# A change to a kernel

A Trainium2 kernel in raw Bass. Each change is traced through the code before it is run; then its result is given, and at the end why.

## The inputs

From the reference program:

~~~python
D_MODEL = 1024
BATCH = 1
SEQ = 512
DEPTH = 2
N_META = 16
CHUNK = 128
EPS = 1e-6
SSD_HEADS = 16
SSD_HEAD_DIM = 64
SSD_INNER = SSD_HEADS * SSD_HEAD_DIM
SSD_GROUPS = 4
SSD_STATE = 128
SSD_CONV = 4
SSD_XBC = SSD_INNER + 2 * SSD_GROUPS * SSD_STATE
RET_HEADS = 4
RET_QK_DIM = 256
RET_V_DIM = 256
RET_QK_WIDTH = RET_HEADS * RET_QK_DIM
RET_WIDTH = RET_HEADS * RET_V_DIM
SB_HEADS = 16
SB_HEAD_DIM = 64
SB_WIDTH = SB_HEADS * SB_HEAD_DIM
LRU_WIDTH = 1024
LRU_BLOCKS = 8
LRU_BLOCK = LRU_WIDTH // LRU_BLOCKS
LRU_CONV = 4
LRU_C = 8.0
FFN_DIM = 2816
FFN_CONV = 3
MIX0_IN = SSD_INNER + SSD_XBC + SSD_HEADS + 2 * RET_QK_WIDTH + 2 * RET_WIDTH
MIX0_OUT = SSD_INNER + RET_WIDTH
MIX1_IN = 3 * SB_WIDTH + 2 * LRU_WIDTH
MIX1_OUT = SB_WIDTH + LRU_WIDTH
kernel_name = 'hybrid_ssd_retention_stickbreak_rglru_block'
~~~

The reference program's inputs, by name, type and shape:

~~~text
x: float32 [1, 512, 1024]
meta_tokens: float32 [16, 1024]
l0_mix_norm: float32 [1024]
l0_w_in: float32 [1024, 7184]
l0_ssd_conv_w: float32 [4, 2048]
l0_ssd_conv_b: float32 [2048]
l0_ssd_dt_bias: float32 [16]
l0_ssd_a_log: float32 [16]
l0_ssd_d: float32 [16]
l0_ssd_norm: float32 [1024]
l0_ret_norm: float32 [1024]
l0_w_out: float32 [2048, 1024]
l0_ffn_norm: float32 [1024]
l0_ffn_w_in: float32 [1024, 5632]
l0_ffn_conv_w: float32 [3, 5632]
l0_ffn_conv_b: float32 [5632]
l0_ffn_w_out: float32 [2816, 1024]
l1_mix_norm: float32 [1024]
l1_w_in: float32 [1024, 5120]
l1_lru_conv_w: float32 [4, 1024]
l1_lru_conv_b: float32 [1024]
l1_lru_wa: float32 [8, 128, 128]
l1_lru_ba: float32 [1024]
l1_lru_wx: float32 [8, 128, 128]
l1_lru_bx: float32 [1024]
l1_lru_lambda: float32 [1024]
l1_w_out: float32 [2048, 1024]
l1_ffn_norm: float32 [1024]
l1_ffn_w_in: float32 [1024, 5632]
l1_ffn_conv_w: float32 [3, 5632]
l1_ffn_conv_b: float32 [5632]
l1_ffn_w_out: float32 [2816, 1024]
final_norm: float32 [1024]
~~~

## The kernel

This version passes the check below. Parts that the changes do not touch are left out, as marked.

~~~python
import concourse.bass as bass
from concourse import mybir
from contextlib import ExitStack
P = 128
D_MODEL, SEQ, N_META = 1024, 512, 16
T = SEQ + N_META
H2 = T // 2
KD = D_MODEL // P
EPS = 1e-6
SSD_HEADS, SSD_GROUPS, HEAD = 16, 4, 64
HPG = SSD_HEADS // SSD_GROUPS
RET_HEADS = 4
# ... lines 13 to 19 left out
SZ = [P, P, P, P, T - 4 * P]
WJ = [T - P * j for j in range(NT)]
OFF = [sum(WJ[:j]) for j in range(NT)]
CAUSAL = sum(WJ)
FULL = OFF[4]
PIECES = [(0, 0, 512, 0, 0, 0), (0, 512, 16, 1, 0, 512), (1, 128, 400, 1, 16, 528),
          (2, 256, 272, 2, 0, 928), (3, 384, 144, 2, 272, 1200), (4, 512, 16, 2, 416, 1344)]
BANKS = [(0, 512, 0), (1, 416, 512), (2, 416, 928)]
# ... lines 28 to 53 left out
def wait_count(eng, sem, n):
    if isinstance(n, int) and n <= 0:
        return
    eng.wait_ge(sem, n)
class Chain:
    def __init__(self, eng, sem):
        self.eng, self.sem, self.base, self.n = eng, sem, 0, 0
    def link(self, ins):
        ins.then_inc(self.sem, 1)
        self.n += 1
        self.eng.wait_ge(self.sem, self.base + self.n)
    def enter(self, i, lo, per):
        self.saved, self.per = self.base + self.n, per
        self.base, self.n = self.saved + per * (i - lo), 0
# ... lines 68 to 70 left out
def build(nc, x_h, vec_h, cst_h, dec_h, w_dt, w_ssd, w_ret, w_out0, w_fi0, w_fo0, w_l1, w_out1, w_fi1, w_fo1,
# ... lines 72 to 75 left out
    with ctx:
        def sb(name, shape, dt=f32, where=ctx):
            return where.enter_context(nc.sbuf_tensor(name, shape, dt))
        def sem(name):
            return ctx.enter_context(nc.semaphore(name))
# ... lines 81 to 99 left out
        with scope() as mix:
            yT = sb("yT", [P, 16, T], f32, mix)
            ub = sb("ub", [P, 2, 3 + T], f32, mix)
            qr, kr = sq, ub[:, :, 3:3 + T]
            vr = sb("vr", [P, 2, T], f32, mix)
            gr = sb("gr", [P, 2, T], f32, mix)
            with scope() as s1:
# ... lines 107 to 112 left out
                cbs = sb("cbs", [P, CAUSAL], f32, s1)
                dec = [sb(f"dec{s}", [P, CAUSAL], f32, s1) for s in range(2)]
# ... lines 115 to 123 left out
            with scope() as s2:
# ... lines 125 to 127 left out
                rk = sb("rk", [P, 2, T], f32, s2)
                rt = sb("rt", [P, T], f32, s2)
                v_tok = sb("v_tok", [P, NT, 256], f32, s2)
                sdec = sb("sdec", [P, CAUSAL], f32, s2)
# ... lines 132 to 136 left out
            with scope() as s3:
# ... lines 138 to 144 left out
                lbuf = sb("lbuf", [P, CAUSAL], f32, s3)
                spb = sb("spb", [P, CAUSAL], f32, s3)
                sp_hi = sb("sp_hi", [P, CAUSAL], f32r, s3)
                sp_lo = sb("sp_lo", [P, CAUSAL], f32r, s3)
                wts = [sb(f"wts{s}", [P, CAUSAL], f32, s3) for s in range(2)]
# ... lines 150 to 164 left out
        sp_ = ctx.enter_context(nc.psum_tensor("small", [P, 4, 512], f32))
# ... lines 166 to 172 left out
        raw_in = [sem(f"raw_in{s}") for s in range(2)]
        hi_done, lo_done, unit_done = sem("hi_done"), sem("lo_done"), sem("unit_done")
        pair_free = [sem(f"pair_free{s}") for s in range(2)]
        vec_in, const_in = sem("vec_in"), sem("const_in")
        h_in = [sem(f"h_in{c}") for c in range(KD // 2)]
        sq_done, acc_done, ssq_done, root_done = (sem(n) for n in ("sq_done", "acc_done", "ssq_done", "root_done"))
        rstd_done, nhi_done, nlo_done = sem("rstd_done"), sem("nhi_done"), sem("nlo_done")
        v_seq, a_seq, g_seq = sem("v_seq"), sem("a_seq"), sem("g_seq")
        yhi_done, ylo_done = sem("yhi_done"), sem("ylo_done")
        cg_done, cu_done, sg_done = sem("cg_done"), sem("cu_done"), sem("sg_done")
        hidf_done, hhi_done, hlo_done = sem("hidf_done"), sem("hhi_done"), sem("hlo_done")
        final_done, out_done = sem("final_done"), sem("out_done")
        dtl_done, aexp_done, cs_done, cs_out = (sem(n) for n in ("dtl_done", "aexp_done", "cs_done", "cs_out"))
        dtx_done, dtT_done, dtok_done, bc_in = sem("dtx_done"), sem("dtT_done"), sem("dtok_done"), sem("bc_in")
        conv_done, silu_done, txs_done, xstok_done, xdt_done = (
            sem(n) for n in ("conv_done", "silu_done", "txs_done", "xstok_done", "xdt_done"))
        tz_done, ztok_done, cb_done, cbs_done = (sem(n) for n in ("tz_done", "ztok_done", "cb_done", "cbs_done"))
        arg_done, e_done, es_done, m_done, y_done, ytok_done = (
            sem(n) for n in ("arg_done", "e_done", "es_done", "m_done", "y_done", "ytok_done"))
        yz_done, ysq_done, yrs_done, yn_done, tout_done, yout_done = (
            sem(n) for n in ("yz_done", "ysq_done", "yrs_done", "yn_done", "tout_done", "yout_done"))
        tab_in, rot_done, tv_done, vtok_done, sc_done, sdec_done = (
            sem(n) for n in ("tab_in", "rot_done", "tv_done", "vtok_done", "sc_done", "sdec_done"))
        o_done, mv_done, rrs_done, on_done, tro_done, yret_done, gs_done = (
            sem(n) for n in ("o_done", "mv_done", "rrs_done", "on_done", "tro_done", "yret_done", "gs_done"))
        gw_in = [sem(f"gw_in{s}") for s in range(2)]
        xc_done, gates_done, tri_done, la_done, lb_done, root1_done = (
            sem(n) for n in ("xc_done", "gates_done", "tri_done", "la_done", "lb_done", "root1_done"))
        z_done, l_done, spf_done, suf_done, w_done, pv_done, so_done = (
# ... lines 202 to 207 stand in the diff
        def _(sp):
            def unit(w, src, kt=KD):
                wait_count(sp, lo_done, w.v - 1)
                sp.dma_start(raw[w.par][:, 0:kt * P], src).then_inc(raw_in[w.par], 16)
            for c in range(KD // 2):
                sp.dma_start(hT[:, 2 * c:2 * c + 2, :], x_h[:, 2 * c:2 * c + 2, :]).then_inc(h_in[c], 16)
                if c == 0:
                    unit(At(0, 0, 0), w_dt[0])
            unit(At(0, 0, 1), w_ssd[0])
            for c in range(1, 6):
                unit(At(6, 0, W_SSD + c), w_ssd[c])
            with sp.Fori(1, SSD_GROUPS) as g:
                for c in range(6):
                    unit(At(6, g, W_SSD + c), w_ssd[6 * g + c])
            for c in range(8):
# ... lines 223 to 233 left out
            def l1_pair(i):
                for b in range(2):
                    for c in range(5):
                        if c == 4:
                            if isinstance(i, int):
# ... lines 239 to 253 left out
        def _(pe):
# ... lines 255 to 301 left out
            def mix_values(wt, val, width, dst, done):
                for i in range(NT):
                    for j in range(i + 1):
                        at = OFF[j] + P * (i - j)
                        ins = pe.matmul(dst(i), wt[0:SZ[j], at:at + SZ[i]], val(j), start=j == 0, stop=j == i)
# ... lines 307 to 320 left out
            def ssd_small(g, step):
                if step == 0:
                    pe.wait_ge(silu_done, g + 1)
                    wait_count(pe, yout_done, g)
                    to_tokens(xcv[:, 0:2, :], 0, txs_done)
                if step == 1:
                    pe.wait_ge(xstok_done, g + 1)
                    to_tokens(zc, 0, tz_done)
                if step == 2:
                    pe.wait_ge(ztok_done, g + 1)
                    causal([xcv[:, 2, :]], [xcv[:, 3, :]], cb_done)
                if step in (3, 4):
                    for h in ((0, 1) if step == 3 else (2, 3)):
                        pe.wait_ge(m_done, HPG * g + h + 1)
                        if h == 0:
                            pe.wait_ge(cbs_done, g + 1)
                        mix_values(dec[h % 2], lambda j: x_dt[0:SZ[j], j, HEAD * h:HEAD * (h + 1)], HEAD,
                                   lambda i: sp_[0:SZ[i], h, HEAD * i:HEAD * (i + 1)], y_done)
# ... lines 339 to 344 left out
            def ssd_stage(g):
                for c in range(6):
                    later = c == 0 and not (isinstance(g, int) and g < 2)
                    hgemm(At(6, g, W_SSD + c), At(6, g, T_SSD + c), after=ssd_back(g - 2) if later else None)
                    ssd_small(g - 1, c)
# ... lines 350 to 352 left out
            def ret_small(r, step):
# ... lines 354 to 357 left out
                if step == 1:
                    pe.wait_ge(vtok_done, r + 1)
                    pe.wait_ge(rot_done, 2 * (r + 1))
                    causal([rk[:, 0, :], rk[:, 1, :]], [rq[:, 0, :], rq[:, 1, :]], sc_done)
# ... lines 362 to 368 left out
            for c in range(8):
                hgemm(At(8, 0, W_RET + c), At(8, 0, T_RET + c),
                      after=ssd_back({0: SSD_GROUPS - 2, 6: SSD_GROUPS - 1}[c]) if c in (0, 6) else None)
                if c < 5:
                    ssd_small(SSD_GROUPS - 1, c)
# ... lines 374 to 384 left out
                def tile(i, s, first_pair):
                    for kh in range(per):
                        gemm(At(2 * per, i, wb + per * s + kh), At(2, i, tb + s), rhs_hi, rhs_lo, k0=kh * kt, kt=kt,
                             first=kh == 0, last=kh == per - 1, ready=ready if first_pair and s == 0 else None)
# ... lines 389 to 394 left out
                for s in range(2):
                    hgemm(At(2, 0, wb + s), At(2, 0, tb + s), ready=(nlo_done, KD * n) if s == 0 else None,
                          after=norm_behind(n) if s == 0 else None)
                with pe.Fori(1, KF) as i:
                    for s in range(2):
                        hgemm(At(2, i, wb + s), At(2, i, tb + s))
            project(W_OUT0 + KD, T_OUT0 + KD, y_hi, y_lo, KD, (ylo_done, KD), per=1)
            ffn_in(W_FI0, T_FI0, 1)
            project(W_FO0, T_FO0, hid_hi, hid_lo, KH, (hlo_done, 0))
            def scores(n, b, e):
                rows = slice(HEAD * e, HEAD * (e + 1))
                causal([ks[b][rows, :]], [qs[b][rows, :]], None, once=True)
                for j, _, _, bk, c0, _ in (PIECES[0], *PIECES[2:]):
                    ins = pe.matmul(sp_[0:SZ[j], bk, c0:c0 + SZ[j]], ident_b[0:SZ[j], 0:SZ[j]],
                                    never[0:SZ[j], 0:SZ[j]], start=False, stop=True, skip_group_check=True)
# ... lines 410 to 415 stand in the diff
                        if lo >= q0 + w:
                            continue
                        lhs = neg_r[0:SZ[j], 0, 0:SZ[j]] if jj == j else neg_r[0:SZ[jj], 1, 0:SZ[j]]
                        at = OFF[jj] + lo - P * jj
                        for part in (sp_hi, sp_lo):
                            ins = pe.matmul(sp_[0:SZ[j], bk, c0 + lo - q0:c0 + w], lhs,
                                            part[0:SZ[jj], at:at + q0 + w - lo], start=False, stop=True,
                                            skip_group_check=True)
                ins.then_inc(suf_done, 1)
# ... lines 425 to 432 stand in the diff
                pe.wait_ge(so_done, 2 * n + 2)
                for i in range(NT):
                    dst = sp_[:, 3, P * i:P * (i + 1)] if i < 4 else sp_[:, 1, 32:32 + SZ[4]]
                    ins = pe.transpose(dst, so_tok[0:SZ[i], i, :], ident[0:SZ[i], 0:SZ[i]])
                ins.then_inc(tso_done, 1)
            def gates(n, b, half_n):
                pe.wait_ge(xc_done, n + 1)
                pe.wait_ge(gw_in[b], 16 * (half_n + 1))
                for gate, (b0, b1, c1) in enumerate(((0, 1, 0), (2, 1, 16))):
                    pe.matmul(sp_[:, b0, 0:512], gw[b][:, gate * P:(gate + 1) * P], xc[:, 0:512],
                              start=True, stop=True)
                    ins = pe.matmul(sp_[:, b1, c1:c1 + 16], gw[b][:, gate * P:(gate + 1) * P], xc[:, 512:T],
                                    start=True, stop=True)
                ins.then_inc(gates_done, 1)
            def v_out(n):
# ... lines 448 to 454 left out
            def l1_small(i, b, unit, half):
                n = 2 * i + b
                before = not (isinstance(n, int) and n == 0)
# ... lines 458 to 503 left out
        def _(act):
            ch = Chain(act, a_seq)
            def split_hi(w, kt=KD):
                act.wait_ge(raw_in[w.par], 16 * (w.half + 1))
                wait_count(act, unit_done, w.v - 1)
                act.activation(whi[w.par][:, 0:kt * P], raw[w.par][:, 0:kt * P], ACT.Copy).then_inc(hi_done, 1)
                act.wait_ge(hi_done, w.v + 1)
            def gained(n, m):
                act.activation(hn_hi[:, m, :], hT[:, m, :], ACT.Copy, scale=pcol(NORMS[n], m)).then_inc(nhi_done, 1)
# ... lines 513 to 546 left out
            def ssd_small(g, step):
                if step == 0:
                    act.wait_ge(pair_free[(T_SSD + 5) % 2], (T_SSD + 5) // 2 + 1 + 3 * g)
                    act.activation(zc[:, 1, :], zc[:, 1, :], ACT.Silu).then_inc(silu_done, 1)
                if step == 1:
                    act.wait_ge(txs_done, g + 1)
                    wait_count(act, ytok_done, HPG * g)
                    act.activation(xs_tok[:, 0:4, :].rearrange("p (b i) c -> p b (i c)", b=2), sp_[:, 0:2, :], ACT.Copy)
                    act.activation(xs_tok[0:SZ[4], 4, :], sp_[0:SZ[4], 2, 0:256], ACT.Copy).then_inc(xstok_done, 1)
                    for h in range(2):
                        decay(g, h)
                if step == 2:
                    act.wait_ge(tz_done, g + 1)
                    wait_count(act, yz_done, g)
                    act.activation(z_tok[:, 0:4, :].rearrange("p (b i) c -> p b (i c)", b=2), sp_[:, 0:2, :], ACT.Copy)
                    act.activation(z_tok[0:SZ[4], 4, :], sp_[0:SZ[4], 2, 0:256], ACT.Copy).then_inc(ztok_done, 1)
                if step == 3:
                    act.wait_ge(cb_done, g + 1)
                    for b, n, at in BANKS:
                        act.activation(cbs[:, at:at + n], sp_[:, b, 0:n], ACT.Copy)
                    act.activation(cbs[0:SZ[4], FULL:CAUSAL], sp_[0:SZ[4], 2, 416:432], ACT.Copy).then_inc(cbs_done, 1)
                if step == 4:
                    for h in range(2, 4):
                        decay(g, h)
                if step == 5:
                    act.wait_ge(yz_done, g + 1)
                    wait_count(act, yrs_done, g)
                    for i in range(NT):
                        ins = act.activation(x_dt[0:SZ[i], i, :], y_tok[0:SZ[i], i, :], ACT.Square,
                                             accum_out=ssq_tok[0:SZ[i], i:i + 1])
                    ins.then_inc(ysq_done, 1)
                if step == 6:
                    act.wait_ge(tout_done, g + 1)
                    for c in range(2):
                        act.activation(yT[:, 2 * g + c, 0:512], sp_[:, 2 * c, :], ACT.Copy, scale=pcol("ssd_norm", 2 * g + c))
                        ins = act.activation(yT[:, 2 * g + c, 512:T], sp_[:, 2 * c + 1, 0:16], ACT.Copy,
                                             scale=pcol("ssd_norm", 2 * g + c))
                    ins.then_inc(yout_done, 1)
            def decay(g, h):
                act.wait_ge(arg_done, HPG * g + h + 1)
                e = dec[h % 2]
                act.activation(e[:, 0:FULL], e[:, 0:FULL], ACT.Exp)
                act.activation(e[0:SZ[4], FULL:CAUSAL], e[0:SZ[4], FULL:CAUSAL], ACT.Exp).then_inc(e_done, 1)
# ... lines 590 to 598 left out
            def ssd_stage(g):
                for c in range(6):
                    split_hi(At(6, g, W_SSD + c + 1))
                    ssd_small(g - 1, c)
                    if c == 0 and not (isinstance(g, int) and g < 2):
                        ssd_small(g - 2, 6)
# ... lines 605 to 615 left out
            def ret_small(r, step):
                if step == 1:
                    act.wait_ge(tv_done, r + 1)
                    wait_count(act, o_done, r)
                    act.activation(v_tok[:, 0:4, :].rearrange("p (b i) c -> p b (i c)", b=2), sp_[:, 0:2, :], ACT.Copy)
                    act.activation(v_tok[0:SZ[4], 4, :], sp_[0:SZ[4], 2, 0:256], ACT.Copy).then_inc(vtok_done, 1)
            for c in range(8):
                split_hi(At(8, 0, W_RET + c + 1))
                if c < 6:
                    ssd_small(SSD_GROUPS - 1, c)
                if c in (0, 6):
                    ssd_small({0: SSD_GROUPS - 2, 6: SSD_GROUPS - 1}[c], 6)
# ... lines 628 to 644 left out
            def y_part(dst, tiles, wb):
                for k, y in enumerate(tiles):
                    act.activation(dst[:, k, :], yT[:, y, :], ACT.Copy).then_inc(yhi_done, 1)
# ... lines 648 to 658 left out
                def tile(i, s, m, last=False):
                    if per == 1 and not last:
                        split_hi(At(2, i, wb + s + 2))
                    if per == 2 and (following or not last):
                        split_hi(At(4, i, wb + 2 * s + 2), KD if last else kt)
                    if per == 2 and not last:
                        split_hi(At(4, i, wb + 2 * s + 3), kt)
                    t = At(2, i, tb + s)
                    act.wait_ge(pair_free[t.par], t.half + 1)
                    square(n, m, s)
                    if following:
                        gained(n, m)
# ... lines 671 to 677 left out
            def ffn_in(wb, tb, L):
# ... lines 679 to 681 left out
                def hid(i):
                    act.wait_ge(hidf_done, KF * L + i)
                    act.activation(hid_hi[:, i - 1, :], hidf[:], ACT.Copy).then_inc(hhi_done, 1)
# ... lines 685 to 702 left out
            project(W_FO0, T_FO0, KH, 2)
            root(2)
            act.wait_ge(spl_done, 1)
            ch.link(act.activation(nspt[:], pcol("lru_lam", 0, 8), ACT.Abs))
            ch.link(act.activation(nspt[:], nspt[:], ACT.Exp, scale=-1.0))
            act.activation(nspt[:], nspt[:], ACT.Ln, bias=1.0).then_inc(spl_ln, 1)
            act.wait_ge(spl_done, 2)
            def soft(n, e):
                act.wait_ge(z_done, 2 * n + e + 1)
                for b, w, at in BANKS:
                    act.activation(lbuf[:, at:at + w], sp_[:, b, 0:w], ACT.Abs)
                ch.link(act.activation(lbuf[0:SZ[4], FULL:CAUSAL], sp_[0:SZ[4], 2, 416:432], ACT.Abs))
                act.activation(lbuf[:, 0:FULL], lbuf[:, 0:FULL], ACT.Exp, scale=-1.0)
                ch.link(act.activation(lbuf[0:SZ[4], FULL:CAUSAL], lbuf[0:SZ[4], FULL:CAUSAL], ACT.Exp, scale=-1.0))
                for b, w, at in BANKS:
# ... lines 718 to 723 stand in the diff
                act.wait_ge(suf_done, 2 * n + e + 1)
                wait_count(act, pv_done, 2 * n + e - 1)
                for b, w, at in BANKS:
                    act.activation(wts[e][:, at:at + w], sp_[:, b, 0:w], ACT.Exp)
                act.activation(wts[e][0:SZ[4], FULL:CAUSAL], sp_[0:SZ[4], 2, 416:432], ACT.Exp).then_inc(w_done, 1)
            def l1_gates(n):
                act.wait_ge(gates_done, n + 1)
                wait_count(act, ylru_done, n)
                for dst, gate, (b0, b1, c1) in ((tr, 0, (0, 1, 0)), (ti, 1, (2, 1, 16))):
                    act.activation(dst[:, 0:512], sp_[:, b0, 0:512], ACT.Tanh, scale=0.5, bias=hb_col(gate, n))
                    ins = act.activation(dst[:, 512:T], sp_[:, b1, c1:c1 + 16], ACT.Tanh, scale=0.5,
                                         bias=hb_col(gate, n))
                ins.then_inc(tri_done, 1)
                act.wait_ge(tri_done, n + 1)
                act.activation(lt[:], tr, ACT.Tanh, scale=nsp_col(n), bias=nsp_col(n))
                act.activation(la[:], tr, ACT.Exp, scale=nsp_col(n), bias=nsp_col(n)).then_inc(la_done, 1)
                act.wait_ge(gu_done, n + 1)
                act.activation(ge[:], ge[:], ACT.Tanh, scale=GELU_C).then_inc(gth_done, 1)
            def l1_v(n):
# ... lines 743 to 749 stand in the diff
                ins.then_inc(svtok_done, 1)
            def l1_heads_out(n, following=True):
                act.wait_ge(tso_done, n + 1)
                act.activation(yT[:, n, 0:512], sp_[:, 3, :], ACT.Copy)
                if following:
                    act.wait_ge(gates_done, n + 2)
                act.activation(yT[:, n, 512:T], sp_[:, 1, 32:48], ACT.Copy).then_inc(ysb_done, 1)
            def hb_col(gate, n):
                return hb[:, gate, bass.ds(n, 1)]
            def nsp_col(n):
                return nsp[:, bass.ds(n, 1)]
            for c in range(5):
                split_hi(At(10, 0, W_L1 + c + 1))
            def l1_block(i, b, early=False):
                n = 2 * i + b
                def split(c):
                    split_hi(At(10, i, W_L1 + 5 * (b + 1) + c))
                before = not (isinstance(n, int) and n == 0)
# ... lines 768 to 791 left out
            with act.Fori(1, 3) as i:
                ch.enter(i, 1, 8)
# ... lines 794 to 812 left out
        def _(ve):
            ch = Chain(ve, v_seq)
            def split_lo(w, kt=KD):
                ve.wait_ge(hi_done, w.v + 1)
                n = slice(0, kt * P)
                ve.tensor_tensor(wlo[w.par][:, n], raw[w.par][:, n], whi[w.par][:, n].bitcast(f32),
                                 ALU.subtract).then_inc(lo_done, 1)
                ve.wait_ge(lo_done, w.v + 1)
            def gained(n, m):
                ve.wait_ge(nhi_done, KD * n + m + 1)
                ve.scalar_tensor_tensor(hn_lo[:, m, :], hT[:, m, :], pcol(NORMS[n], m), hn_hi[:, m, :].bitcast(f32),
                                        ALU.mult, ALU.subtract).then_inc(nlo_done, 1)
            def add_squares(n, m, s, first=False):
# ... lines 826 to 829 left out
                else:
                    ve.wait_ge(acc_done, KD * n + m)
                    ve.tensor_tensor(acc[:], acc[:], sq[:, s, :], ALU.add).then_inc(acc_done, 1)
# ... lines 833 to 843 left out
            def conv(dst, src, taps, w0, b0, link, done):
                link(ve.tensor_scalar(dst, src[:, taps - 1:taps - 1 + T], w0(taps - 1), b0, ALU.mult, ALU.add))
                for k in range(taps - 2, -1, -1):
                    ins = ve.scalar_tensor_tensor(dst, src[:, k:k + T], w0(k), dst, ALU.mult, ALU.add)
# ... lines 848 to 856 left out
            for m in range(KD):
# ... lines 858 to 860 left out
                if m == 0:
                    split_lo(At(0, 0, 0))
# ... lines 863 to 867 left out
            split_lo(At(0, 0, 1))
# ... lines 869 to 873 left out
            ve.tensor_scalar(dtx, dtx, pcol("ssd_dtb", rows=16), None, ALU.add).then_inc(dtx_done, 1)
            split_lo(At(6, 0, W_SSD + 1))
            ve.wait_ge(dtl_done, 1)
            ch.link(ve.scalar_tensor_tensor(dtx, dtx, 0.0, dtl, ALU.max, ALU.add))
            ve.wait_ge(aexp_done, 1)
            ch.link(ve.tensor_scalar(dtl, dtx, aexp[:, 0:1], -1.0, ALU.mult, ALU.mult))
            ve.tensor_tensor_scan(csr, one_row, dtl, 0.0, ALU.mult, ALU.add).then_inc(cs_done, 1)
# ... lines 881 to 899 left out
            def ssd_small(g, step):
                if step == 1:
                    for h in range(2):
                        args(g, h)
                    ve.wait_ge(xstok_done, g + 1)
                    wait_count(ve, y_done, HPG * g)
                    dts = dt_tok[:, :, bass.ds(HPG * g, HPG)]
                    ve.tensor_tensor(heads(x_dt[:, 0:4, :]), heads(xs_tok[:, 0:4, :]), bc4(dts[:, 0:4, :], P), ALU.mult)
                    ch.link(ve.tensor_tensor(heads(x_dt[0:SZ[4], 4:5, :]), heads(xs_tok[0:SZ[4], 4:5, :]),
                                             bc4(dts[0:SZ[4], 4:5, :], SZ[4]), ALU.mult))
                    skip = pcol("ssd_d", HPG * g, HPG).unsqueeze(1).to_broadcast([P, 4, HPG])
                    ve.tensor_tensor(heads(xs_tok[:, 0:4, :]), heads(xs_tok[:, 0:4, :]), bc4(skip, P), ALU.mult)
                    ch.link(ve.tensor_tensor(heads(xs_tok[0:SZ[4], 4:5, :]), heads(xs_tok[0:SZ[4], 4:5, :]),
                                             bc4(skip[0:SZ[4], 0:1, :], SZ[4]), ALU.mult))
                if step in (3, 4):
                    for h in ((0, 1) if step == 3 else (2, 3)):
                        ve.wait_ge(es_done, HPG * g + h + 1)
                        ve.wait_ge(cbs_done, g + 1)
                        e = dec[h % 2]
                        ve.tensor_tensor(e[:, 0:FULL], e[:, 0:FULL], cbs[:, 0:FULL], ALU.mult)
                        ve.tensor_tensor(e[0:SZ[4], FULL:CAUSAL], e[0:SZ[4], FULL:CAUSAL], cbs[0:SZ[4], FULL:CAUSAL],
                                         ALU.mult).then_inc(m_done, 1)
                if step == 5:
                    take(g, 2)
                    take(g, 3)
                    ve.wait_ge(ytok_done, HPG * (g + 1))
                    ve.wait_ge(ztok_done, g + 1)
                    ve.tensor_tensor(y_tok[:, 0:4, :], y_tok[:, 0:4, :], z_tok[:, 0:4, :], ALU.mult)
                    ve.tensor_tensor(y_tok[0:SZ[4], 4, :], y_tok[0:SZ[4], 4, :], z_tok[0:SZ[4], 4, :],
                                     ALU.mult).then_inc(yz_done, 1)
                if step == 6:
                    ve.wait_ge(yrs_done, g + 1)
                    for i in range(NT):
                        ins = ve.tensor_scalar(y_tok[0:SZ[i], i, :], y_tok[0:SZ[i], i, :], rs_tok[0:SZ[i], i:i + 1],
                                               None, ALU.mult)
                    ins.then_inc(yn_done, 1)
# ... lines 936 to 939 left out
            def args(g, h):
# ... lines 941 to 943 left out
                for j in range(NT):
                    ins = ve.tensor_scalar(dec[h % 2][0:SZ[j], OFF[j]:OFF[j] + WJ[j]], cs_bc[0:SZ[j], h, P * j:T],
                                           ncs_tok[0:SZ[j], j, bass.ds(HPG * g + h, 1)], 0.0, ALU.add, ALU.min)
                ins.then_inc(arg_done, 1)
            def take(g, h):
# ... lines 949 to 952 left out
                ve.tensor_tensor(y_tok[:, 0:4, c], sp_[:, h, 0:256].rearrange("p (i d) -> p i d", d=HEAD),
                                 xs_tok[:, 0:4, c], ALU.add)
                ve.tensor_tensor(y_tok[0:SZ[4], 4, c], sp_[0:SZ[4], h, 256:320], xs_tok[0:SZ[4], 4, c],
                                 ALU.add).then_inc(ytok_done, 1)
# ... lines 957 to 961 left out
                                       ALU.mult)
            ins.then_inc(dtok_done, 1)
            for c in range(5):
                split_lo(At(6, 0, W_SSD + c + 2))
                ssd_tile(0, c)
                if c < 4:
                    ssd_conv(0, c)
            def ssd_slot(g, c, w, tile, conv_):
                if c == 3:
                    ssd_small(g, 3)
                    split_lo(w)
                    tile(2)
                    ssd_heads(g)
                elif c == 4:
                    split_lo(w)
# ... lines 977 to 989 stand in the diff
                    if c == 0 and not (isinstance(g, int) and g < 2):
                        ssd_small(g - 2, 6)
                    ssd_slot(g - 1, c, At(6, g, W_SSD + c + 1),
                             lambda t: ssd_tile(g - 1, 5) if t < 0 else ssd_tile(g, t), lambda t: ssd_conv(g, t))
            ve.wait_ge(dtok_done, 1)
            ssd_stage(1)
            with ve.Fori(2, SSD_GROUPS) as g:
                ch.enter(g, 2, 14)
                ssd_stage(g)
            ch.leave(2, SSD_GROUPS)
            def ret_tile(r, c):
                if c < 2:
                    wait_count(ve, rot_done, 2 * r - 1)
                elif c < 4:
                    wait_count(ve, rot_done, 2 * r)
                elif c < 6:
# ... lines 1006 to 1008 left out
                evacuate(At(8, r, W_RET + c), At(8, r, T_RET + c), halves((qr, kr, vr, gr)[c // 2][:, c % 2, :]))
            def rotate(r, dst, src, last_tile, link):
                t = At(8, r, T_RET + last_tile)
                ve.wait_ge(pair_free[t.par], t.half + 1)
                wait_count(ve, sc_done, r)
                cos, sin = rope[:, 0, :], rope[:, 1, :]
                ve.tensor_tensor(rt[:], src[:, 1, :], sin, ALU.mult)
                link(ve.tensor_tensor(dst[:, 0, :], src[:, 0, :], cos, ALU.mult))
                link(ve.tensor_tensor(dst[:, 0, :], dst[:, 0, :], rt[:], ALU.subtract))
                ve.tensor_tensor(rt[:], src[:, 1, :], cos, ALU.mult)
                link(ve.tensor_tensor(dst[:, 1, :], src[:, 0, :], sin, ALU.mult))
                ve.tensor_tensor(dst[:, 1, :], dst[:, 1, :], rt[:], ALU.add).then_inc(rot_done, 1)
            def ret_small(r, step):
                if step == 2:
                    ve.wait_ge(sc_done, r + 1)
                    wait_count(ve, o_done, r)
                    for j, q0, n, b, c0, at in PIECES:
                        d0 = q0 - P * j
                        ins = ve.tensor_tensor(sdec[0:SZ[j], at:at + n], sp_[0:SZ[j], b, c0:c0 + n],
                                               rdec[0:SZ[j], r, d0:d0 + n], ALU.mult)
                    ins.then_inc(sdec_done, 1)
                if step == 4:
# ... lines 1031 to 1040 left out
                    for i in range(NT):
                        ins = ve.tensor_scalar(o_tok[0:SZ[i], i, :], sp_[0:SZ[i], i // 2, (i % 2) * 256:(i % 2) * 256 + 256],
                                               mv[0:SZ[i], i, 0:1], ret_rs[0:SZ[i], i:i + 1], ALU.subtract, ALU.mult)
                    ins.then_inc(on_done, 1)
                if step == 6:
                    ve.wait_ge(gs_done, 2 * (r + 1))
                    ve.wait_ge(tro_done, r + 1)
                    for c in range(2):
                        gain = pcol("ret_norm", 2 * r + c)
                        ve.scalar_tensor_tensor(yT[:, 8 + 2 * r + c, 0:512], sp_[:, 2 * c, :], gain, gr[:, c, 0:512],
                                                ALU.mult, ALU.mult)
                        ins = ve.scalar_tensor_tensor(yT[:, 8 + 2 * r + c, 512:T], sp_[:, 2 * c + 1, 0:16], gain,
                                                      gr[:, c, 512:T], ALU.mult, ALU.mult)
                    ins.then_inc(yret_done, 1)
            def ret_stage(r):
                for c in range(8):
# ... lines 1057 to 1062 stand in the diff
                        rotate(r, rq, qr, 1, ch.link)
                    if c == 4:
                        rotate(r, rk, kr, 3, ch.link)
                    ret_small(r - 1, c)
            for c in range(8):
                if c in (0, 6):
                    ssd_small({0: SSD_GROUPS - 2, 6: SSD_GROUPS - 1}[c], 6)
                ssd_slot(SSD_GROUPS - 1, c, At(8, 0, W_RET + c + 1),
                         lambda t: ssd_tile(SSD_GROUPS - 1, 5) if t < 0 else ret_tile(0, t), lambda t: None)
            ve.wait_ge(yout_done, SSD_GROUPS)
# ... lines 1073 to 1080 stand in the diff
                ret_stage(r)
            ch.leave(2, RET_HEADS)
            def y_part(dst_hi, dst_lo, tiles, wb, count):
                for k, y in enumerate(tiles):
                    ve.wait_ge(yhi_done, count + k + 1)
                    ve.tensor_tensor(dst_lo[:, k, :], yT[:, y, :], dst_hi[:, k, :].bitcast(f32),
                                     ALU.subtract).then_inc(ylo_done, 1)
                    if k == 5:
                        split_lo(At(0, 0, wb + 1))
            def add_tile(w, t, m):
                ve.wait_ge(unit_done, w.v + 1)
                ve.tensor_tensor(halves(hT[:, m, :]), gout(t.par), halves(hT[:, m, :]), ALU.add)\
                  .then_inc(pair_free[t.par], 1)
            ret_tile(RET_HEADS - 1, 7)
            y_part(hn_hi, hn_lo, EARLY[0], W_OUT0, 0)
            for c in range(1, 8):
                split_lo(At(0, 0, W_OUT0 + c + 1))
# ... lines 1098 to 1101 left out
            def project(wb, tb, kt, n, per=2, following=True):
                if per == 2:
                    split_lo(At(0, 0, wb + 1), kt)
                def tile(i, s, m, last=False):
                    if per == 1 and not last:
                        split_lo(At(2, i, wb + s + 2))
                    if per == 2 and (following or not last):
                        split_lo(At(4, i, wb + 2 * s + 2), KD if last else kt)
                    if per == 2 and not last:
                        split_lo(At(4, i, wb + 2 * s + 3), kt)
                    add_tile(At(2 * per, i, wb + per * s + per - 1), At(2, i, tb + s), m)
                    add_squares(n, m, s, first=isinstance(m, int) and m == 0)
                    if following:
                        gained(n, m)
# ... lines 1116 to 1122 left out
            def ffn_in(wb, tb, L):
# ... lines 1124 to 1136 left out
                def lo(i):
                    ve.wait_ge(hhi_done, KF * L + i)
                    ve.tensor_tensor(hid_lo[:, i - 1, :], hidf[:], hid_hi[:, i - 1, :].bitcast(f32),
                                     ALU.subtract).then_inc(hlo_done, 1)
# ... lines 1141 to 1144 left out
                split_lo(At(2, 0, wb + 1))
                split_lo(At(2, 0, wb + 2))
                f_conv(0, 0, cg, cg_done)
                def pair(i, kt=KD):
                    split_lo(At(2, i, wb + 1))
                    slot_a(i)
                    split_lo(At(2, i, wb + 2), kt)
# ... lines 1152 to 1154 left out
                with ve.Fori(2, KF - 1) as i:
                    ch.enter(i, 2, 4)
# ... lines 1157 to 1160 left out
                lo(KF)
            y_part(y_hi, y_lo, LATE[0], W_OUT0 + KD, KD)
            project(W_OUT0 + KD, T_OUT0 + KD, KD, 1, per=1)
            invert(1)
            ffn_in(W_FI0, T_FI0, 0)
            project(W_FO0, T_FO0, KH, 2)
            invert(2)
            ch.link(ve.memset(ubx[:, 0:3], 0.0))
            ve.tensor_scalar(hb[:, 0, :], pcol("lru_ba", 0, 8), 0.5, None, ALU.mult)
            ve.tensor_scalar(hb[:, 1, :], pcol("lru_bx", 0, 8), 0.5, None, ALU.mult)
            ve.tensor_scalar(nsp[:], pcol("lru_lam", 0, 8), -1.0, 0.0, ALU.mult, ALU.max).then_inc(spl_done, 1)
            ve.wait_ge(spl_ln, 1)
            ve.wait_ge(spl_done, 1)
            ch.link(ve.tensor_tensor(nsp[:], nsp[:], nspt[:], ALU.add))
            ve.tensor_scalar(nsp[:], nsp[:], -0.5 * LRU_C, None, ALU.mult).then_inc(spl_done, 1)
# ... lines 1176 to 1190 stand in the diff
                    wait_count(ve, tso_done, n)
                c = slice(HEAD * e, HEAD * (e + 1))
                ve.tensor_copy(so_tok[:, 0:4, c], sp_[:, 3, 0:256].rearrange("p (i d) -> p i d", d=HEAD))
                ve.tensor_copy(so_tok[0:SZ[4], 4, c], sp_[0:SZ[4], 3, 256:320]).then_inc(so_done, 1)
            def l1_tile(i, b, c):
                n = 2 * i + b
                w, t = At(10, i, W_L1 + 5 * b + c), At(10, i, T_L1 + 5 * b + c)
                if c < 2:
                    wait_count(ve, z_done, 2 * n - 2)
                if c == 2:
                    wait_count(ve, tvs_done, n)
                if c == 4:
                    wait_count(ve, xc_done, n)
                dst = (qs[b % 2][:], ks[b % 2][:], vs, gt, ubx[:, 3:3 + T])[c]
                evacuate(w, t, halves(dst), SB_SCALE if c == 0 else None)
# ... lines 1206 to 1211 left out
            def gelu_in(n):
                wait_count(ve, ylru_done, n)
                ch.link(ve.tensor_tensor(ge[:], gt, gt, ALU.mult))
                ch.link(ve.tensor_scalar(ge[:], ge[:], 0.044715, 1.0, ALU.mult, ALU.add))
                ve.tensor_tensor(ge[:], ge[:], gt, ALU.mult).then_inc(gu_done, 1)
            def lru_var(n):
                ve.wait_ge(la_done, n + 1)
                ve.scalar_tensor_tensor(ti[:], ti[:], 1.0, xc, ALU.add, ALU.mult)
                ch.link(ve.tensor_scalar(lb[:], lt[:], -1.0, 1.0, ALU.mult, ALU.add))
# ... lines 1221 to 1223 left out
            def gelu_out(n):
                ve.wait_ge(gth_done, n + 1)
                ch.link(ve.scalar_tensor_tensor(ge[:], ge[:], 1.0, gt, ALU.add, ALU.mult))
            def lru_out(n):
                ve.wait_ge(root1_done, n + 1)
                ch.link(ve.tensor_tensor(lb[:], lb[:], ti[:], ALU.mult))
                ch.link(ve.tensor_tensor_scan(tr, la[:], lb[:], 0.0, ALU.mult, ALU.add))
                ve.scalar_tensor_tensor(yT[:, 8 + n, :], ge[:], 0.5, tr, ALU.mult, ALU.mult).then_inc(ylru_done, 1)
            for c in range(4):
                split_lo(At(10, 0, W_L1 + c + 1))
                l1_tile(0, 0, c)
            split_lo(At(10, 0, W_L1 + 5))
            def l1_block(i, b, early=False):
                n = 2 * i + b
                def split(c):
                    split_lo(At(10, i, W_L1 + 5 * (b + 1) + c))
                def tile(c):
                    if early:
                        add_tile(At(0, 0, W_OUT1 + c), At(0, 0, T_OUT1 + c), c)
                    else:
                        l1_tile(i, b + 1, c)
# ... lines 1245 to 1251 left out
                if not (isinstance(n, int) and n == 0):
                    take_head(n - 1, 1)
                    lru_out(n - 1)
                gelu_in(n)
                split(2)
                tile(0)
                soft(n, 0)
                split(3)
                tile(1)
                lru_var(n)
                split(4)
                tile(2)
                gelu_out(n)
                take_head(n, 0)
                tile(3)
                soft(n, 1)
                split(5)
# ... lines 1269 to 1275 stand in the diff
            l1_block(3, 0)
            l1_block(3, 1, early=True)
            add_tile(At(0, 0, W_OUT1 + 4), At(0, 0, T_OUT1 + 4), 4)
            take_head(7, 1)
            split_lo(At(0, 0, W_OUT1 + 6))
            lru_out(7)
            for c in (5, 6):
                add_tile(At(0, 0, W_OUT1 + c), At(0, 0, T_OUT1 + c), c)
                split_lo(At(0, 0, W_OUT1 + c + 2))
            add_tile(At(0, 0, W_OUT1 + 7), At(0, 0, T_OUT1 + 7), 7)
            y_part(y_hi, y_lo, LATE[1], W_OUT1 + KD, 3 * KD)
            project(W_OUT1 + KD, T_OUT1 + KD, KD, 3, per=1)
            invert(3)
            ffn_in(W_FI1, T_FI1, 1)
            project(W_FO1, T_FO1, KH, 4, following=False)
# ... lines 1291 to 1295 left out
        def _(po):
# ... lines 1297 to 1307 left out
            with po.Fori(0, SSD_GROUPS) as g:
                ch.enter(g, 0, 1)
# ... lines 1310 to 1313 left out
                po.tensor_scalar(rs_tok[:, 0:4], ssq_tok[:, 0:4], 1.0 / 256, EPS, ALU.mult, ALU.add)
                ch.link(po.tensor_scalar(rs_tok[0:SZ[4], 4:5], ssq_tok[0:SZ[4], 4:5], 1.0 / 256, EPS, ALU.mult, ALU.add))
# ... lines 1316 to 1320 left out
            with po.Fori(0, RET_HEADS) as r:
                ch.enter(r, 0, 1)
                await_count(mv_done, r + 1, 5)
                po.tensor_scalar(ret_rs[:, 0:4], mv[:, 0:4, 1], 1.0, EPS, ALU.mult, ALU.add)
                ch.link(po.tensor_scalar(ret_rs[0:SZ[4], 4:5], mv[0:SZ[4], 4:5, 1], 1.0, EPS, ALU.mult, ALU.add))
# ... lines 1326 to 1403 left out
~~~

## The check

Each version is built for the chip and then run in the instruction-level simulator with its race detector on. The run must end, and the outputs must be finite and agree with the reference within bounds. A version can fail by a data race, a semaphore race, a deadlock, NaN or inf, wrong values, a read of memory that it has not written, or a refusal by the build. The simulator fills memory that was never written with NaN and refuses most reads of bytes that still belong to an earlier tile.

## Change 1, to the kernel above

~~~diff
--- before.py
+++ after.py
@@ -202,6 +202,7 @@
             sem(n) for n in ("z_done", "l_done", "spf_done", "suf_done", "w_done", "pv_done", "so_done"))
         tvs_done, svtok_done, tso_done, ysb_done, gu_done, gth_done, ylru_done = (
             sem(n) for n in ("tvs_done", "svtok_done", "tso_done", "ysb_done", "gu_done", "gth_done", "ylru_done"))
+        sum_done, sphi_done = sem("sum_done"), sem("sphi_done")
         prep_done, spl_done, spl_ln = sem("prep_done"), sem("spl_done"), sem("spl_ln")
         block = ctx.enter_context(nc.Block())
         @block.sync
@@ -410,6 +411,8 @@
                 ins.then_inc(z_done, 1)
             def suffix(n, e):
                 pe.wait_ge(spf_done, 2 * n + e + 1)
+                if e == 0:
+                    pe.wait_ge(svtok_done, n + 1)
                 for j, q0, w, bk, c0, _ in PIECES:
                     for jj in range(j, NT):
                         lo = max(q0, P * jj)
@@ -425,8 +428,6 @@
             def values(n, e):
                 pe.wait_ge(w_done, 2 * n + e + 1)
                 wait_count(pe, so_done, 2 * n + e)
-                if e == 0:
-                    pe.wait_ge(svtok_done, n + 1)
                 mix_values(wts[e], lambda j: sv_tok[0:SZ[j], j, HEAD * e:HEAD * (e + 1)], HEAD,
                            lambda i: sp_[0:SZ[i], 3, HEAD * i:HEAD * (i + 1)], pv_done)
             def heads_out(n):
@@ -718,6 +719,13 @@
                     if b == 2:
                         act.activation(lbuf[0:SZ[4], FULL:CAUSAL], lbuf[0:SZ[4], FULL:CAUSAL], ACT.Ln, bias=1.0)
                     act.activation(lbuf[:, at:at + w], lbuf[:, at:at + w], ACT.Ln, bias=1.0).then_inc(l_done, 1)
+                if e == 0:
+                    l1_v_last(n)
+                for b, w, at in BANKS:
+                    act.wait_ge(sum_done, 3 * (2 * n + e) + b + 1)
+                    if b == 2:
+                        act.activation(sp_hi[0:SZ[4], FULL:CAUSAL], spb[0:SZ[4], FULL:CAUSAL], ACT.Copy)
+                    act.activation(sp_hi[:, at:at + w], spb[:, at:at + w], ACT.Copy).then_inc(sphi_done, 1)
             def load_exp():
                 act.activation(idle_a[:, 0:1], eps_col[:], ACT.Exp)
             def weigh(n, e):
@@ -743,7 +751,7 @@
                 act.wait_ge(tvs_done, n + 1)
                 wait_count(act, pv_done, 2 * n)
                 act.activation(sv_tok[:, 0:4, :], sp_[:, 3, :].rearrange("p (i c) -> p i c", c=P), ACT.Copy)
-                act.wait_ge(z_done, 2 * n + 1)
+            def l1_v_last(n):
                 for e, (bk, c0) in enumerate(V_LAST):
                     ins = act.activation(sv_tok[0:SZ[4], 4, HEAD * e:HEAD * (e + 1)], sp_[0:SZ[4], bk, c0:c0 + HEAD],
                                          ACT.Copy)
@@ -977,13 +985,17 @@
                     ssd_small(g, 4)
                     tile(3)
                     conv_(2)
+                elif c == 5:
+                    ssd_small(g, 5)
+                    split_lo(w)
+                    tile(4)
                     conv_(3)
                 else:
                     split_lo(w)
                     tile(c - 1)
                     if c in (1, 2):
                         conv_(c - 1)
-                    if c < 6:
+                    if c < 3:
                         ssd_small(g, c)
             def ssd_stage(g):
                 for c in range(6):
@@ -1057,6 +1069,9 @@
                     split_lo(At(8, r, W_RET + c + 1))
                     if c == 0:
                         ret_tile(r - 1, 7)
+                        if isinstance(r, int) and r == 1:
+                            ve.wait_ge(rot_done, 1)
+                            rotate(0, rk, kr, 3, ch.link)
                     else:
                         ret_tile(r, c - 1)
                     if c == 2:
@@ -1073,8 +1088,6 @@
             ve.memset(ret_nh[:], -0.5).then_inc(prep_done, 1)
             ve.wait_ge(tab_in, 32)
             rotate(0, rq, qr, 1, ch.link)
-            ve.wait_ge(rot_done, 1)
-            rotate(0, rk, kr, 3, ch.link)
             ret_stage(1)
             with ve.Fori(2, RET_HEADS) as r:
                 ch.enter(r, 2, 7)
@@ -1176,15 +1189,19 @@
             def soft(n, e):
                 for b, w, at in BANKS:
                     ve.wait_ge(l_done, 3 * (2 * n + e) + b + 1)
-                    ve.scalar_tensor_tensor(spb[:, at:at + w], sp_[:, b, 0:w], 0.0, lbuf[:, at:at + w], ALU.max, ALU.add)
-                ch.link(ve.scalar_tensor_tensor(spb[0:SZ[4], FULL:CAUSAL], sp_[0:SZ[4], 2, 416:432], 0.0,
-                                                lbuf[0:SZ[4], FULL:CAUSAL], ALU.max, ALU.add))
-                wait_count(ve, suf_done, 2 * n + e)
-                ve.tensor_copy(sp_hi[:, 0:FULL], spb[:, 0:FULL])
-                ch.link(ve.tensor_copy(sp_hi[0:SZ[4], FULL:CAUSAL], spb[0:SZ[4], FULL:CAUSAL]))
-                ve.tensor_tensor(sp_lo[:, 0:FULL], spb[:, 0:FULL], sp_hi[:, 0:FULL].bitcast(f32), ALU.subtract)
-                ve.tensor_tensor(sp_lo[0:SZ[4], FULL:CAUSAL], spb[0:SZ[4], FULL:CAUSAL],
-                                 sp_hi[0:SZ[4], FULL:CAUSAL].bitcast(f32), ALU.subtract).then_inc(spf_done, 1)
+                    if b == 2:
+                        ve.scalar_tensor_tensor(spb[0:SZ[4], FULL:CAUSAL], sp_[0:SZ[4], 2, 416:432], 0.0,
+                                                lbuf[0:SZ[4], FULL:CAUSAL], ALU.max, ALU.add)
+                    ve.scalar_tensor_tensor(spb[:, at:at + w], sp_[:, b, 0:w], 0.0, lbuf[:, at:at + w], ALU.max,
+                                            ALU.add).then_inc(sum_done, 1)
+                for b, w, at in BANKS:
+                    ve.wait_ge(sphi_done, 3 * (2 * n + e) + b + 1)
+                    if b == 2:
+                        ve.tensor_tensor(sp_lo[0:SZ[4], FULL:CAUSAL], spb[0:SZ[4], FULL:CAUSAL],
+                                         sp_hi[0:SZ[4], FULL:CAUSAL].bitcast(f32), ALU.subtract)
+                    ins = ve.tensor_tensor(sp_lo[:, at:at + w], spb[:, at:at + w], sp_hi[:, at:at + w].bitcast(f32),
+                                           ALU.subtract)
+                ins.then_inc(spf_done, 1)
             def take_head(n, e):
                 ve.wait_ge(pv_done, 2 * n + e + 1)
                 if e == 0:
@@ -1269,7 +1286,7 @@
             for b in range(2):
                 l1_block(0, b)
             with ve.Fori(1, 3) as i:
-                ch.enter(i, 1, 30)
+                ch.enter(i, 1, 22)
                 for b in range(2):
                     l1_block(i, b)
             ch.leave(1, 3)
~~~

### Trace

1. Hunks, in order.
- Semaphores: `sum_done` and `sphi_done` are added.
- PE: `svtok_done, n + 1` moves from `values` to `suffix`, e == 0 only.
- ACT `soft`: `l1_v_last(n)` for e == 0, then three waits on `sum_done` and four copies spb to sp_hi, three of which raise `sphi_done`.
- ACT `l1_v` loses its `z_done` wait, and the V_LAST copies become `l1_v_last`.
- VE `ssd_slot`: c == 5 gets its own branch with `ssd_small(g, 5)` first, and `conv_(3)` leaves c == 4.
- VE `ret_stage`: the rk rotation of head 0 moves inside `ret_stage(1)`, slot 0.
- VE `soft`: the sum is published per bank, sp_hi comes from ACT, and sp_lo is made per bank.
- `ch.enter(i, 1, 30)` becomes 22.

2. Geometry. T = 528, WJ = 528, 400, 272, 144, 16, and OFF = 0, 528, 928, 1200, 1344. FULL = 1344 and CAUSAL = 1360. BANKS cover 0:512, 512:928, 928:1344, and the b == 2 extras cover 1344:1360 on 16 partitions. Together the new writes to spb, sp_hi and sp_lo cover exactly what the old ones did. Unwritten rows of the last 16 columns are not read, since `part[0:SZ[jj], ...]` stops at 16 for jj = 4.

3. Counts. `soft` raises `sum_done` three times per head: n = 0, e = 0 gives 1..3; n = 3, e = 1 gives 22..24; n = 7, e = 1 gives 46..48. The ACT wait `3 * (2 * n + e) + b + 1` asks for those same values, and `sphi_done` mirrors them. Each has one producer engine, so no foreign increment can meet a wait. For b == 2 the small instruction comes first and the counted one second on a strict FIFO engine.

4. Chain constant. The old VE `soft` held two `ch.link` calls, run for two heads and two blocks: 8 per trip. The new one holds none. 30 - 8 = 22, as written. ACT's `ch.enter(i, 1, 8)` counts two links times four softs; the added ACT code links nothing.

5. Does sp_lo read spb too early on VE? It waits `sphi_done`, which follows ACT's wait on `sum_done`, so spb's write has completed. This covers the same-engine read-after-write, the 1344:1360 piece included.

6. Is sp_hi overwritten while PE still reads the previous head? The explicit `wait_count(ve, suf_done, 2 * n + e)` is gone. ACT's `soft` starts with `act.wait_ge(z_done, 2 * n + e + 1)`. Those scores overwrite banks 0 to 2, which the previous suffix filled, so PE issued them after that suffix. Matmuls complete in program order on PE, so z_done implies the sp_hi and sp_lo reads are over. VE's sp_lo write inherits this through `sphi_done`.

7. spb and lbuf reuse. VE's next write of spb follows its own earlier wait on the third `sphi_done`, after ACT's last read. ACT's next Abs into lbuf follows its wait on the third `sum_done`, after VE's last read. Both are ordered.

8. PE reads sp_hi after `spf_done`. That increment follows all three `sphi_done` waits on VE, so ACT's writes are covered. Operand legality: ACT Copy into an f32r SBUF tile is the form `split_hi` uses for whi; spb is f32 in SBUF. Copy is in every activation table set, so no load is forced.

9. sv_tok. `values(n, 0)` no longer waits for `svtok_done`, but `suffix(n, 0)` does and stands before it on PE, since values needs w_done, which needs suf_done. `l1_v_last` needs tvs_done and pv_done; both are waited on in `l1_v(n)`. Is `l1_v(n)` ahead of `soft(n, 0)` on ACT? Lines 768 to 791 are left out. The old `z_done` wait in `l1_v` would have had no use after soft, so the printed lines point to ahead. The new read follows soft's own z_done wait, so scores have landed.

10. V_LAST against writes. The old z_done wait shows that its banks are shared with scores. The next PE write there is `suffix(n, 0)`, and the new `svtok_done` wait closes it.

11. V_LAST against VE. After l_done, VE reads `sp_[:, b, 0:w]` while ACT now reads V_LAST in those banks on partitions 0:16. Nothing orders the two. The Trainium skill, in its PSUM page, says two engines on one bank and quadrant collide, reads against reads included. No bytes are written, so no value or ordinary race arises. If the race detector applies the rule to two reads, this is a bank conflict; V_LAST's exact banks are in omitted lines. It remains the open risk.

12. Can the new ACT block in `soft` deadlock? For head (n, 0), VE must first pass `take_head(n - 1, 1)`, `lru_out(n - 1)`, `gelu_in(n)`, `split(2)` and `tile(0)`. take_head needs weigh(n-1, 1), which precedes these scores. lru_out needs root1_done n. ACT's `l1_gates(n)` itself waits `ylru_done, n`, so that root is earlier on ACT, and gates use the banks scores overwrite. `split(2)` needs ACT's split_hi, whose place is in omitted lines; so do splits 3 and 4 for head (n, 1). The printed lines show no cycle.

13. `ssd_slot` c == 5: take(g, 2) and take(g, 3) need y_done for heads 2 and 3. PE gives them in slot 4 after `hgemm(W_SSD + 4)`, whose low half VE split in slot 3, and m_done came in VE slot 4. So putting step 5 before `split_lo(w)` waits on nothing later. Steps 3 and 4 have branches of their own, steps 1 and 2 stay under c < 3, and step 0 is empty on VE. Links per stage stay the same, so 14 holds.

14. `conv_(3)` now comes after `tile(4)`. Tile 4 is a z tile and tile 5 is taken in the next stage, so the conv source in ub is not overwritten in between. If ACT waited for this conv in slot 4, before `split_hi(W_SSD + 6)`, VE's `split_lo(w)` would never proceed. ACT's silu lines are left out, so this cannot be decided.

15. Rotation. `rotate(0, rq)` raises rot_done to 1. In `ret_stage(1)` slot 0 the wait for 1 protects rt, and the rk rotation raises it to 2. ret_tile(1, 0) needs 1 and ret_tile(1, 2) needs 2; both come later in the queue, so kr is still head 0's. PE's `causal` for head 0 waits for 2 in its step 1, and VE needs nothing from it in slot 0. rk is first written after the yout_done wait. The Fori r is not an int, so the rotation runs once, with its links before `ch.enter(r, 2, 7)`.

16. Weighing. No printed line gives a certain fault. The riskiest new access is ACT's V_LAST read: against PE it is closed by `pe.wait_ge(svtok_done, n + 1)` in `suffix`, while against VE it is a read beside a read. Ranked risks: a cycle through the unseen ACT order of silus or splits, then that bank conflict. The forecast is a pass.

Verdict before the run: it passes the check (chance of passing: 70 in 100).

### Result

The version failed with a data race.

~~~text
PsumBankConflict: PSUM bank conflict (core 0): DVE READ(small) and the earlier Activation READ(small) both use PSUM bank 5, partitions 0-31, and nothing orders them: the earlier instruction is Activation instruction #415 and engine DVE is only synchronized with Activation instructions through #412.
Prior Instruction I-9652 : ACT Activation out=[dt.float32@sv_tok_set+512:[[640, 16], [1, 64]]] in=[dt.float32@small_set+928:[[2048, 16], [1, 64]], 0, 1, 0] func=ActivationFunctionType.Copy 
Current Instruction I-12588 : DVE TensorScalarPtr wait:S[l_done]>=2 out=[dt.float32@spb_set+512:[[1360, 128], [1, 416]]] in=[dt.float32@small_set+512:[[2048, 128], [1, 416]], 0, dt.float32@lbuf_set+512:[[1360, 128], [1, 416]]] op0=AluOpType.max reverse0=False op1=AluOpType.add reverse1=False apply_transpose=False is_tensor_scalar_addr=False is_scalar_tensor_tensor=True is_tensor_tensor_scan=False negate_second_output=False  update:S[sum_done]++1
~~~

## Trying a fix

Step 11 found this fault. `Activation` #415 reads `small` at 928, `sp_[0:16, 1, 416:480]`; `DVE` reads bank 1 (bank 5 overall) after `l_done` >= 2, synchronized only through #412, bank 1's `Ln`. The `V_LAST` copies must precede that `l_done` increment.

~~~diff
--- before.py
+++ after.py
@@ -717,9 +717,9 @@
                 ch.link(act.activation(lbuf[0:SZ[4], FULL:CAUSAL], lbuf[0:SZ[4], FULL:CAUSAL], ACT.Exp, scale=-1.0))
                 for b, w, at in BANKS:
+                    if e == 0 and b == 1:
+                        l1_v_last(n)
                     if b == 2:
                         act.activation(lbuf[0:SZ[4], FULL:CAUSAL], lbuf[0:SZ[4], FULL:CAUSAL], ACT.Ln, bias=1.0)
                     act.activation(lbuf[:, at:at + w], lbuf[:, at:at + w], ACT.Ln, bias=1.0).then_inc(l_done, 1)
-                if e == 0:
-                    l1_v_last(n)
                 for b, w, at in BANKS:
                     act.wait_ge(sum_done, 3 * (2 * n + e) + b + 1)
~~~

Both `V_LAST` copies now stand on ACT after `z_done` and before the `Ln` that publishes bank 1, so the DVE reads of banks 1 and 2 follow them. Bank 0 is filled by scores and likely holds no part of `V_LAST`. `svtok_done` still rises once per block and is still awaited in `suffix`; no chain link changes. What remains is a later fault hidden by this one, such as a wait cycle through the left-out ACT order. A pass is likely. Chance of passing: 80 in 100.

The patched version passed the check.

The run confirms that the conflict is gone and no later fault appears; the patched version was not run on a chip. The patch cures the fault and keeps the change otherwise. It gives up publishing bank 1 ahead of the copies. "Must precede" is too strong: VE could instead wait on `svtok_done` before reading bank 1. `V_LAST` is defined in a left-out line. That it has no column in bank 0 is borne out by the pass: VE may still read bank 0 beside the copies, and the check met no conflict there.

## Why change 1 failed

The deciding rule is in the message and on the PSUM page of the Trainium skill: two engines on one bank and quadrant conflict, reads against reads included, even on disjoint columns.

Before the change the copies stood in `l1_v`, after its `z_done` wait. The place of that call is not printed; it likely precedes `soft`, so ACT's FIFO put the copies before the `l_done` increments. A chip could be harmed: the skill page reports an error and wrong read data where such accesses overlap. Whether these two would overlap in time on a chip was not tested.

The trace in hindsight. Step 11 found the exact pair, "Nothing orders the two", then discounted it. It made the fault depend on whether the detector "applies the rule to two reads", although the PSUM page it had just cited includes reads against reads. Its "no value or ordinary race arises" is false as to values: that page says colliding reads mostly return wrong data.

It also left the bank open as "in omitted lines". The printed code narrows it. The old `act.wait_ge(z_done, 2 * n + 1)` before the copies points to a bank that scores write. Scores fill all 512 columns of bank 0, while `PIECES` leaves columns 416 and up of bank 1, and 432 and up of bank 2, free. VE's `soft` reads both banks.

Step 16 then ranked an unprinted ACT cycle above the conflict and forecast a pass. The patched version keeps the `conv_(3)` move that step 14 left undecided, and the check met no deadlock there.

To carry over. When a PSUM access, a read included, moves on its engine past the increment that lets another engine into that bank, check the pair by bank and quadrant, with two reads counted as a conflict even on disjoint columns.
